# Reordering of the first layer's modulation and first projections, of the last attention head's PSUM banks, and of the first head's vector work

A Trainium2 kernel in raw Bass, reviewed for correctness before it was run.

## The reference

~~~python
import math
import jax, jax.numpy as jnp
from jax import lax
import numpy as np
D_MODEL = 1024
BATCH = 1
SEQ = 512
DEPTH = 2
DEC_BATCH = 8
DEC_SEQ = 8
PAST_LEN = 256
PAGE_SIZE = 128
N_MIXERS = 2
N_A_LAYERS = (DEPTH + 1) // 2
N_B_LAYERS = DEPTH // 2
A_HEADS = 8
A_KDIM = 128
A_VDIM = 256
A_QK_WIDTH = A_HEADS * A_KDIM
A_V_WIDTH = A_HEADS * A_VDIM
A_CHUNK = 32
B_GROUPS = ((128, 1), (512, 4), (2048, 16))
B_HEADS_PER_GROUP = 4
B_HEAD_DIM = 128
B_N_HEADS = len(B_GROUPS) * B_HEADS_PER_GROUP
B_WIDTH = B_N_HEADS * B_HEAD_DIM
B_QBLOCK = 128
ROPE_THETA = 10000.0
EPS = 1e-6
kernel_name = 'hgrn2_dilated_swa_adaln_decode_step'
def rmsnorm(x, w):
    xf = x.astype(jnp.float32)
    y = xf * lax.rsqrt(jnp.mean(xf * xf, axis=-1, keepdims=True) + EPS)
    return (y * w.astype(jnp.float32)).astype(x.dtype)
def adaln(x, c, norm_w, w_ada, b_ada):
    ada = jax.nn.silu(c) @ w_ada + b_ada
    shift, scale, gate = jnp.split(ada, 3, axis=-1)
    h = rmsnorm(x, norm_w) * (1 + scale[:, None]) + shift[:, None]
    return h, gate[:, None]
def rope(x, pos):
    half = x.shape[-1] // 2
    inv = ROPE_THETA ** (-jnp.arange(half, dtype=jnp.float32) / half)
    ang = pos.astype(jnp.float32)[:, None] * inv[None]
    cos = jnp.cos(ang)[None, :, None, :]
    sin = jnp.sin(ang)[None, :, None, :]
    xf = x.astype(jnp.float32)
    x1, x2 = xf[..., :half], xf[..., half:]
    return jnp.concatenate([x1 * cos - x2 * sin, x2 * cos + x1 * sin], axis=-1).astype(x.dtype)
def hgrn2_scan(q, k, v, logf, s0):
    B, L, H, dk = q.shape
    dv = v.shape[-1]
    C = math.gcd(L, A_CHUNK)
    n = L // C
    def to_chunks(a):
        return a.reshape(B, n, C, H, a.shape[-1]).transpose(1, 0, 3, 2, 4)
    causal = jnp.tril(jnp.ones((C, C), dtype=bool))
    def step(S, inp):
        qc, kc, vc, gc = inp
        b = jnp.cumsum(gc, axis=2)
        rel = jnp.where(causal[None, None, :, :, None],
                        b[:, :, :, None, :] - b[:, :, None, :, :], -jnp.inf)
        A = jnp.einsum('bhtc,bhsc,bhtsc->bhts', qc, kc, jnp.exp(rel))
        o = (jnp.einsum('bhts,bhsv->bhtv', A, vc)
             + jnp.einsum('bhtc,bhcv->bhtv', qc * jnp.exp(b), S))
        b_last = b[:, :, -1:, :]
        S_new = (jnp.exp(b_last[:, :, 0, :])[..., None] * S
                 + jnp.einsum('bhsc,bhsv->bhcv', kc * jnp.exp(b_last - b), vc))
        return S_new, o
    S, o = lax.scan(step, s0, (to_chunks(q), to_chunks(k), to_chunks(v), to_chunks(logf)))
    o = o.transpose(1, 0, 3, 2, 4).reshape(B, L, H, dv)
    return o, S
def hgrn2_mixer(h, s0, lb, w_in, b_f, g_norm_w, w_out):
    B, L, _ = h.shape
    proj = h @ w_in
    q, f, i, z = jnp.split(proj, [A_QK_WIDTH, 2 * A_QK_WIDTH, 2 * A_QK_WIDTH + A_V_WIDTH], axis=-1)
    q = jax.nn.silu(q.astype(jnp.float32)).reshape(B, L, A_HEADS, A_KDIM)
    f = lb + (1.0 - lb) * jax.nn.sigmoid((f + b_f).astype(jnp.float32))
    logf = jnp.log(f).reshape(B, L, A_HEADS, A_KDIM)
    k = (1.0 - f).reshape(B, L, A_HEADS, A_KDIM)
    v = i.astype(jnp.float32).reshape(B, L, A_HEADS, A_VDIM)
    o, S = hgrn2_scan(q, k, v, logf, s0.astype(jnp.float32))
    o = rmsnorm(o, g_norm_w).reshape(B, L, A_V_WIDTH).astype(h.dtype)
    y = (o * jax.nn.silu(z)) @ w_out
    return y, S.astype(s0.dtype)
def dilated_window_attn(q, k, v, q_start, k_start, dilation, n_keys):
    B, Lq, Hg, hd = q.shape
    QB = math.gcd(Lq, B_QBLOCK)
    nb = Lq // QB
    offs = jnp.arange(n_keys, dtype=jnp.int32) * dilation
    scale = hd ** -0.5
    def block(args):
        qb, bi = args
        qpos = q_start + bi * QB + jnp.arange(QB, dtype=jnp.int32)
        kidx = qpos[:, None] - offs[None, :] - k_start
        valid = kidx >= 0
        kidx = jnp.maximum(kidx, 0)
        kg = k[:, kidx].astype(jnp.float32)
        vg = v[:, kidx].astype(jnp.float32)
        s = jnp.einsum('bqhd,bqnhd->bqhn', qb.astype(jnp.float32), kg) * scale
        s = jnp.where(valid[None, :, None, :], s, -jnp.inf)
        lse = jax.nn.logsumexp(s, axis=-1)
        p = jnp.exp(s - lse[..., None])
        o = jnp.einsum('bqhn,bqnhd->bqhd', p, vg)
        return o, lse
    qblocks = q.reshape(B, nb, QB, Hg, hd).transpose(1, 0, 2, 3, 4)
    o, lse = lax.map(block, (qblocks, jnp.arange(nb, dtype=jnp.int32)))
    o = o.transpose(1, 0, 2, 3, 4).reshape(B, Lq, Hg, hd)
    lse = lse.transpose(1, 0, 2, 3).reshape(B, Lq, Hg)
    return o, lse
def dilated_mixer(h, pos, start, bufs, w_in, q_norm_w, k_norm_w, w_out):
    B, L, _ = h.shape
    proj = h @ w_in
    q, k, v, z = jnp.split(proj, 4, axis=-1)
    q = rope(rmsnorm(q.reshape(B, L, B_N_HEADS, B_HEAD_DIM), q_norm_w), pos)
    k = rope(rmsnorm(k.reshape(B, L, B_N_HEADS, B_HEAD_DIM), k_norm_w), pos)
    v = v.reshape(B, L, B_N_HEADS, B_HEAD_DIM)
    outs, lses, rows = [], [], []
    for g, (window, dil) in enumerate(B_GROUPS):
        sl = slice(g * B_HEADS_PER_GROUP, (g + 1) * B_HEADS_PER_GROUP)
        qg, kg, vg = q[:, :, sl], k[:, :, sl], v[:, :, sl]
        rows.append(jnp.stack([kg, vg], axis=2))
        if bufs is None:
            k_all, v_all, k_start = kg, vg, start
        else:
            buf = bufs[g]
            k_all = jnp.concatenate([buf[:, :, 0].astype(kg.dtype), kg], axis=1)
            v_all = jnp.concatenate([buf[:, :, 1].astype(vg.dtype), vg], axis=1)
            k_start = start - buf.shape[1]
        o, lse = dilated_window_attn(qg, k_all, v_all, start, k_start, dil, window // dil + 1)
        outs.append(o)
        lses.append(lse)
    lam = jax.nn.softmax(jnp.stack(lses, axis=0), axis=0)
    o = jnp.concatenate([outs[g] * lam[g][..., None] for g in range(len(B_GROUPS))], axis=2)
    o = o.reshape(B, L, B_WIDTH).astype(h.dtype)
    y = (o * jax.nn.silu(z)) @ w_out
    return y, rows
def trunk(x, c, start, state_hgrn, kv_bufs, norm_w, ada_w, ada_b, a_lower_bounds,
          a_w_in, a_b_f, a_g_norm_w, a_w_out, b_w_in, b_q_norm_w, b_k_norm_w, b_w_out):
    B, L, _ = x.shape
    pos = start + jnp.arange(L, dtype=jnp.int32)
    lb_all = jnp.cumsum(jax.nn.softmax(a_lower_bounds.astype(jnp.float32), axis=0), axis=0)
    new_hgrn = []
    new_kv = [[] for _ in B_GROUPS]
    for i in range(DEPTH):
        h, gate = adaln(x, c, norm_w[i], ada_w[i], ada_b[i])
        j = i // N_MIXERS
        if i % N_MIXERS == 0:
            if state_hgrn is None:
                s0 = jnp.zeros((B, A_HEADS, A_KDIM, A_VDIM), x.dtype)
            else:
                s0 = state_hgrn[j]
            y, s_new = hgrn2_mixer(h, s0, lb_all[i], a_w_in[j], a_b_f[j], a_g_norm_w[j], a_w_out[j])
            new_hgrn.append(s_new)
        else:
            bufs = None if kv_bufs is None else tuple(buf[j] for buf in kv_bufs)
            y, rows = dilated_mixer(h, pos, start, bufs, b_w_in[j], b_q_norm_w[j], b_k_norm_w[j], b_w_out[j])
            for g, (window, _) in enumerate(B_GROUPS):
                if kv_bufs is None:
                    new_kv[g].append(rows[g][:, L - min(window, L):])
                else:
                    new_kv[g].append(rows[g])
        x = x + gate * y
    kv_out = [jnp.stack(r, axis=0) for r in new_kv]
    return x, jnp.stack(new_hgrn, axis=0), kv_out[0], kv_out[1], kv_out[2]
def setup_inputs(seed: int = 0) -> dict:
    key = jax.random.key(seed)
    ks = jax.random.split(key, 24)
    nrm = jax.random.normal
    f32 = jnp.float32
    Hg, hd = B_HEADS_PER_GROUP, B_HEAD_DIM
    return {
        'x_prompt': nrm(ks[0], (BATCH, SEQ, D_MODEL), f32),
        'x_sample': nrm(ks[1], (DEC_BATCH, DEC_SEQ, D_MODEL), f32),
        'state_hgrn': 0.5 * nrm(ks[2], (N_A_LAYERS, DEC_BATCH, A_HEADS, A_KDIM, A_VDIM), f32),
        'cache_kv_w128': nrm(ks[3], (N_B_LAYERS, DEC_BATCH, min(128, PAST_LEN), 2, Hg, hd), f32),
        'cache_kv_w512': nrm(ks[4], (N_B_LAYERS, DEC_BATCH, min(512, PAST_LEN), 2, Hg, hd), f32),
        'cache_kv_w2048': nrm(ks[5], (N_B_LAYERS, DEC_BATCH, min(2048, PAST_LEN), 2, Hg, hd), f32),
        'c_prompt': nrm(ks[6], (BATCH, D_MODEL), f32),
        'c_sample': nrm(ks[7], (DEC_BATCH, D_MODEL), f32),
        'norm_w': 1.0 + 0.01 * nrm(ks[8], (DEPTH, D_MODEL), f32),
        'ada_w': 0.5 * D_MODEL ** -0.5 * nrm(ks[9], (DEPTH, D_MODEL, 3 * D_MODEL), f32),
        'ada_b': 0.01 * nrm(ks[10], (DEPTH, 3 * D_MODEL), f32),
        'a_lower_bounds': 0.1 * nrm(ks[11], (DEPTH, A_QK_WIDTH), f32),
        'a_w_in': D_MODEL ** -0.5 * nrm(ks[12], (N_A_LAYERS, D_MODEL, 2 * A_QK_WIDTH + 2 * A_V_WIDTH), f32),
        'a_b_f': 0.1 * nrm(ks[13], (N_A_LAYERS, A_QK_WIDTH), f32),
        'a_g_norm_w': 1.0 + 0.01 * nrm(ks[14], (N_A_LAYERS, A_VDIM), f32),
        'a_w_out': A_V_WIDTH ** -0.5 * nrm(ks[15], (N_A_LAYERS, A_V_WIDTH, D_MODEL), f32),
        'b_w_in': D_MODEL ** -0.5 * nrm(ks[16], (N_B_LAYERS, D_MODEL, 4 * B_WIDTH), f32),
        'b_q_norm_w': 1.0 + 0.01 * nrm(ks[17], (N_B_LAYERS, B_HEAD_DIM), f32),
        'b_k_norm_w': 1.0 + 0.01 * nrm(ks[18], (N_B_LAYERS, B_HEAD_DIM), f32),
        'b_w_out': B_WIDTH ** -0.5 * nrm(ks[19], (N_B_LAYERS, B_WIDTH, D_MODEL), f32),
    }
def reference(x_prompt, x_sample, state_hgrn, cache_kv_w128, cache_kv_w512, cache_kv_w2048,
              c_prompt, c_sample, norm_w, ada_w, ada_b, a_lower_bounds, a_w_in, a_b_f,
              a_g_norm_w, a_w_out, b_w_in, b_q_norm_w, b_k_norm_w, b_w_out):
    y_prompt, hgrn_prompt, kv128_prompt, kv512_prompt, kv2048_prompt = trunk(
        x_prompt, c_prompt, 0, None, None, norm_w, ada_w, ada_b, a_lower_bounds,
        a_w_in, a_b_f, a_g_norm_w, a_w_out, b_w_in, b_q_norm_w, b_k_norm_w, b_w_out)
    y_sample, hgrn_sample, kv128_sample, kv512_sample, kv2048_sample = trunk(
        x_sample, c_sample, PAST_LEN, state_hgrn, (cache_kv_w128, cache_kv_w512, cache_kv_w2048),
        norm_w, ada_w, ada_b, a_lower_bounds, a_w_in, a_b_f, a_g_norm_w, a_w_out,
        b_w_in, b_q_norm_w, b_k_norm_w, b_w_out)
    return (y_prompt, y_sample, hgrn_prompt, hgrn_sample, kv128_prompt, kv128_sample,
            kv512_prompt, kv512_sample, kv2048_prompt, kv2048_sample)
_drawn_inputs = setup_inputs
def setup_inputs(seed=0):
    import zlib
    import numpy as np
    out = dict(_drawn_inputs(seed))
    spreads = {}
    factors = {'cache_kv_w128': 5.913,
     'cache_kv_w512': 8.0,
     'cache_kv_w2048': 8.0,
     'norm_w': 5.781,
     'a_g_norm_w': 8.0,
     'b_q_norm_w': 8.0,
     'b_k_norm_w': 8.0,
     'a_b_f': 3.167}
    for name, (base, spread) in spreads.items():
        noise = np.random.default_rng([zlib.crc32(name.encode()), seed]).standard_normal(out[name].shape)
        drawn = base * np.exp(spread * noise) if base else spread * noise
        out[name] = __import__('jax').numpy.asarray(drawn.astype(out[name].dtype))
    for name, factor in factors.items():
        out[name] = (out[name] * factor).astype(out[name].dtype)
    return out
~~~

## The kernel before

This version passed the check below.

Parts that the change does not touch are left out, as marked.

~~~python
from contextlib import ExitStack
import numpy as np
import concourse.bass as bass
from concourse import mybir
F32 = mybir.dt.float32
F32R = mybir.dt.float32r
U8 = mybir.dt.uint8
ALU = mybir.AluOpType
ACT = mybir.ActivationFunctionType
AX_X = mybir.AxisListType.X
P = 128
D = 1024
KD = D // P
TP = 512
DB, DS = 8, 8
TS = DB * DS
T = TP + TS
HT = T // 2
HP = TP // 2
HS = HP + TS
NC_ = DB + 1
PAST = 256
EPS = 1e-6
AH, ADK, ADV = 8, 128, 256
QKW, VW = AH * ADK, AH * ADV
CH = TP // P
LEVELS = (1, 2, 4, 8, 16, 32, 64)
MASKED = 5
BL = 32
NB = CH + 1
XS = 8
BH, BHD = 12, 128
BW = BH * BHD
GH = 4
WINDOWS = ((128, 1), (512, 4), (2048, 16))
THETA = 10000.0
NEG = -1.0e30
HALF = 1024
RAWS = 3
SPLITS = 3
KVS = 5
TICKETS = 6
# ... lines 43 to 46 left out
def constants():
# ... lines 48 to 83 left out
    out["c_masks"] = np.tile(np.concatenate(parts, 1), (2, 1))
# ... lines 85 to 99 left out
def program(nc, I, O):
    with ExitStack() as ctx:
        def sb(name, shape, dt=F32, stack=ctx):
            return stack.enter_context(nc.sbuf_tensor(name, shape, dt))
        def sem(name):
            return ctx.enter_context(nc.semaphore(name))
# ... lines 106 to 124 left out
        PARAMS = (("ada_b", 2 * 3 * KD), ("norm_w", 2 * KD), ("a_lower_bounds", 2 * AH), ("a_b_f", AH), ("a_g_norm_w", 2))
        NPAR = sum(n for _, n in PARAMS)
# ... lines 127 to 134 left out
        xpark = nc.dram_tensor("xpark", (P, KD * T), F32, kind="Internal").ap()
        PJ = ctx.enter_context(nc.psum_tensor("PJ", [P, 4, 512], F32))
        X = ctx.enter_context(nc.psum_tensor("X", [P, 4, 512], F32))
        ada_banks = (X[:, 3, :], PJ[:, 3, :])
        ada_t0 = X[:, 3, 0:16 * NC_].rearrange("p (m n) -> p m n", n=NC_)
        WARM = 12
        FIRST_ADA = ((0, X[:, 2, :]), (2, PJ[:, 3, :]), (1, X[:, 2, :]), (3, X[:, 0, :]))
# ... lines 142 to 268 left out
        FIRST = index[("a", 0, 0)]
        FIRST_SPLIT = split_no[("a", 0, 0)][0]
        UNIT_HOME = (0, 1, 2, 3, 4, 5, 6, 0, 1, 2, 3, 4)
# ... lines 272 to 331 left out
        def split_hi(key):
# ... lines 333 to 337 left out
            size = stream[index[key]][2] * stream[index[key]][3]
            act.activation(hi_buffer(key)[:, 0:size], raw_buffer(key)[:, 0:size], ACT.Copy).then_inc(hi_done, 1)
        def split_lo(key):
            dve = nc.vector
# ... lines 342 to 386 left out
        def low_half(n, src, dst):
            nc.scalar.activation(dst, src[TS:P], ACT.Copy).then_inc(low_out, 1)
        def add_halves(n, src, low, out):
            nc.vector.wait_ge(low_out, n + 1)
# ... lines 391 to 394 left out
        def project_ada(n, bank):
# ... lines 396 to 402 left out
            last.then_inc(raw_used, 1)
        def first_ada(i):
            c, out = FIRST_ADA[i]
            nc.tensor.wait_ge(pre_in[c], 64)
# ... lines 407 to 410 left out
            last.then_inc(pre_used, 1)
        def first_ada_rows(eng, i, copy):
            c, src = FIRST_ADA[i]
            eng.wait_ge(pre_used, i + 1)
            copy(adr0[:, c], src).then_inc(adr_done, 1)
        def turn_ada(rows, c, out):
            nc.tensor.wait_ge(adr_done, c + 1)
            for q in range(4):
# ... lines 419 to 492 left out
        def second_norm_act(act, chain):
# ... lines 494 to 499 left out
            for n, (k, t0, t1) in enumerate(NORM_PARTS):
# ... lines 501 to 506 left out
                if n == 1:
                    act.wait_ge(pre_used, 5)
                    act.activation(late_adr, X[:, 3, :], ACT.Copy).then_inc(adr_done, 1)
            act.wait_ge(n_hs, 3)
            act.activation(h_hi[:, :, TP:T], xa[:, :, TP:T], ACT.Copy).then_inc(n_hx, 1)
        FIRST_HALVES = ((0, TP // 2), (TP // 2, TP))
        NORM_PARTS = tuple((0, *x) for x in FIRST_HALVES) + tuple((k, 0, TP) for k in range(1, KD))
# ... lines 514 to 564 left out
        def first_pe(pe):
            pe.wait_ge(s_x[0], 32)
            for k in range(KD):
# ... lines 568 to 572 left out
                for t in range(CH):
                    pe.transpose(rows[:, t * P:(t + 1) * P], x_row[:, t, k * P:(k + 1) * P], ident[:])
                pe.transpose(seqs, x_row[0:TS, CH, k * P:(k + 1) * P], ident[0:TS, 0:TS]).then_inc(x_t, 1)
                if k == 3:
                    pe.wait_ge(par_in, 16 * len(PARAMS))
                    pe.transpose(X[:, 2, 0:NPAR], par_rows, ident[0:NPAR, 0:NPAR]).then_inc(par_t, 1)
                if k == 4:
                    pe.wait_ge(ones_done, 3)
                    first_norm_pe(0)
                if k == 6:
                    first_norm_pe(1)
                if k == 5:
                    pe.wait_ge(c_sb, 1)
                    pe.wait_ge(par_done, 1)
                    first_ada(0)
            first_norm_pe(2)
            first_norm_pe(3)
            first_norm_pe(4)
            pe.wait_ge(s_fold, 16)
            pe.wait_ge(x_sb, KD)
            first_ada(1)
            turn_ada(adr0[:, 0], 0, ada_t0[:, 0:4])
            turn_ada(adr0[:, 2], 1, ada_t0[:, 8:12])
            for _ in range(12):
                pe.matmul(X[:, 2, 0:P], ones[:], ones[:], start=True, stop=True)
            for k in range(KD):
                first_tickets(pe, k)
                if k == 0:
                    first_ada(2)
                if k == 1:
                    pe.wait_ge(n_r, 1)
                    first_ada(3)
                    turn_ada(adr0[:, 1], 2, ada_t0[:, 4:8])
                    turn_ada(adr0[:, 3], 3, ada_t0[:, 12:16])
        def first_tickets(pe, k):
            pe.wait_ge(n_hx, k + 1)
            pe.wait_ge(n_lo, k + 1)
            for t in range(2):
                pe.wait_ge(raw_split, t + 1)
                wh, wl = parts_of(("w", 0, t))
                for i, (a, b) in enumerate(((wh, h_hi), (wh, h_lo), (wl, h_hi))):
                    for e in range(2):
                        last = pe.matmul(PJ[:, 2 * t + e, 0:HT], a[:, k, :], b[:, k, e * HT:(e + 1) * HT],
                                         start=(k == 0 and i == 0), stop=(k == KD - 1 and i == 2))
                if k == KD - 1:
                    last.then_inc(pj_ready, 1)
        def first_act(act, chain):
# ... lines 620 to 633 left out
            split_hi(("w", 0, 1))
            copy = lambda out, src: act.activation(out, src, ACT.Copy)
            for k in range(KD):
                act.wait_ge(n_xr, k + 1)
                act.wait_ge(amp_done, k // 4 + 1)
                chain(act.activation(oz[:, k, 0:TP], oz[:, k, 0:TP], ACT.Identity, scale=amp[:, k, 0:1],
                                     bias=ada[:, 0, k, 0:1]))
                act.wait_ge(n_hs, k // 4 + 1)
                act.activation(h_hi[:, k, 0:T], oz[:, k, :], ACT.Copy).then_inc(n_hx, 1)
                if k == 3:
                    first_ada_rows(act, 2, copy)
                    first_ada_rows(act, 3, copy)
        def first_dve(dve, chain):
            def scale_x(k):
                dve.tensor_tensor(oz[:, k, 0:TP], xT[:, k, 0:TP], rn[:, 0:TP], ALU.mult).then_inc(n_xr, 1)
            def low(k):
                dve.wait_ge(n_hx, k + 1)
                dve.tensor_tensor(h_hi[:, k, T:T + TS], oz[:, k, TP:T], h_hi[:, k, TP:T].bitcast(F32), ALU.subtract)
                dve.tensor_tensor(h_lo[:, k, :], oz[:, k, :], h_hi[:, k, 0:T].bitcast(F32), ALU.subtract).then_inc(n_lo, 1)
            def amplitudes(half):
                k0, k1 = 4 * half, 4 * half + 4
                dve.wait_ge(adt_done, 2 * half + 2)
                read_ada(0, k0, k1, ada_t0[:, k0:k1])
                read_ada(0, KD + k0, KD + k1, ada_t0[:, KD + k0:KD + k1])
                dve.wait_ge(ada_done, 2 * half + 2)
                make_amp(0, k0, k1)
                dve.wait_ge(amp_done, half + 1)
                xs = oz[:, k0:k1, TP:T].rearrange("p k (b t) -> p k b t", b=DB)
                by = lambda x: x.unsqueeze(3).to_broadcast([P, 4, DB, DS])
                chain(dve.tensor_tensor(xs, xs, by(amp[:, k0:k1, 1:]), ALU.mult))
                dve.tensor_tensor(xs, xs, by(ada[:, 0, k0:k1, 1:]), ALU.add).then_inc(n_hs, 1)
            for k in range(KD):
# ... lines 666 to 671 left out
                if k == 7:
                    first_ada_rows(dve, 0, dve.tensor_copy)
                if k == 4:
                    dve.wait_ge(par_t, 1)
                    dve.tensor_copy(params[:], X[:, 2, 0:NPAR]).then_inc(par_done, 1)
                    dve.wait_ge(par_done, 1)
            chain(dve.tensor_tensor(lb[:, 0], lbr[:, 0], lbr[:, 1], ALU.max))
            chain(dve.tensor_tensor(lbr, lbr, lb[:, 0].unsqueeze(1).to_broadcast([P, 2, AH]), ALU.subtract))
            dve.tensor_copy(lb[:], lbr).then_inc(lb_in, 1)
            dve.wait_ge(x_sb, KD)
            dve.wait_ge(n_r, 1)
            chain(dve.tensor_tensor(oz[:, 0:KD, TP:T], xT[:, :, TP:T],
                                    rn[:, TP:T].unsqueeze(1).to_broadcast([P, KD, TS]), ALU.mult))
            first_ada_rows(dve, 1, dve.tensor_copy)
            scale_x(0)
            scale_x(1)
            amplitudes(0)
            scale_x(2)
            low(0)
            split_lo(("w", 0, 1))
            low(1)
            scale_x(3)
            low(2)
            scale_x(4)
            scale_x(5)
            low(3)
# ... lines 698 to 788 left out
        def act_step(act, chain, h):
# ... lines 790 to 796 left out
            def z_sigmoid(h, j):
                act.wait_ge(pj_ready, ticket_w(h, 4 + j) + 1)
                act.activation(halves(oz[:, 2 * h + j, :]), pj(j), ACT.Sigmoid).then_inc(z_sig, 1)
            def level_exps(i0, i1):
                for x in range(XS * h + i0, XS * h + i1):
# ... lines 802 to 804 left out
            if new:
                if h == 0:
                    act.wait_ge(par_done, 1)
                    nc.scalar.preload_act_table_set("sigmoid_and_others")
                act.wait_ge(pj_ready, ticket_w(h, 0) + 1)
# ... lines 810 to 835 left out
            if new:
# ... lines 837 to 848 left out
                act.activation(v_[:, b, 0:CH, :].rearrange("p c v -> p (c v)"),
                               PJ[:, 0:2, :].rearrange("p e n -> p (e n)"), ACT.Copy).then_inc(pj_read[0], 1)
            if scan:
                act.wait_ge(kt_ready, g + 1)
                act.activation(kr[:].rearrange("p c k -> p (c k)"), X[:, 3, :], ACT.Copy).then_inc(kr_done, 1)
                if new:
                    level_exps(4, 5)
                if h == AH:
                    act.wait_ge(up_ready, g + 1)
                    act.wait_ge(sp_out, 16 * g)
                    act.activation(sc[:, 0], X[:, 0, 0:ADV], ACT.Copy).then_inc(at_done, 1)
                act.wait_ge(orow_ready, g + 1)
                act.activation(orow[:], X[:, 2, 0:ADV], ACT.Copy).then_inc(orow_done, 1)
            if new:
                level_exps(5 if scan else 6, XS)
            if new:
# ... lines 865 to 868 left out
                if h < AH - 1:
                    act.wait_ge(raw_used, 4 + 4 * h)
                    act.activation(adr[:], PJ[:, 3, :], ACT.Copy).then_inc(adr_done, 1)
                ahead(5, 6)
                for j in range(2):
# ... lines 874 to 926 left out
        def dve_sub(dve, h, i):
# ... lines 928 to 931 left out
            if i < 7:
                L = LEVELS[i]
# ... lines 934 to 942 left out
        def dve_step(dve, chain, h):
# ... lines 944 to 965 left out
            if end:
                dve.wait_ge(r_done, f + 1)
                for j in range(2):
                    dve.scalar_tensor_tensor(out=sq0[:, 1, 0:TP], in0=X[:, 2 + j, :], scalar=gw[:, j:j + 1],
                                             in1=sq0[:, 0, 0:TP], op0=ALU.mult, op1=ALU.mult)
                    chain(dve.scalar_tensor_tensor(out=sq0[:, 1, TP:T], in0=os_[:, j], scalar=gw[:, j:j + 1],
                                                   in1=sq0[:, 0, TP:T], op0=ALU.mult, op1=ALU.mult))
                    dve.tensor_tensor(oz[:, 2 * f + j], oz[:, 2 * f + j], sq0[:, 1], ALU.mult).then_inc(fin_done, 1)
                    dve.wait_ge(fin_done, 2 * f + j + 1)
            if h > AH:
# ... lines 976 to 1086 left out
        def level_blocks(i):
            L = LEVELS[i - 1]
# ... lines 1089 to 1124 left out
        def pe_turn_seq_keys(pe, g):
# ... lines 1126 to 1128 left out
            else:
                pe.wait_ge(at_done, 1)
            pe.transpose(X[:, bank, c0:c0 + P], kh[:, TP:T + TS], ident[:]).then_inc(kt_ready, 1)
        def seq_keys_at(g):
            return (1, 0) if g < AH - 1 else (2, 384)
# ... lines 1134 to 1297 left out
        def oz_hi(n0, n1):
            act = nc.scalar
            act.wait_ge(pj_ready, OUT0)
            for n in range(n0, n1):
                act.wait_ge(fin_done, n + 1)
                act.activation(o_hi(n), oz[:, n, :], ACT.Copy).then_inc(oh_done, 1)
        def oz_lo(n0, n1):
            for n in range(n0, n1):
# ... lines 1306 to 1347 left out
        MS = 4 * P + 3 * TS
# ... lines 1349 to 1385 left out
        xpark1 = nc.dram_tensor("xpark1", (P, KD * T), F32, kind="Internal").ap()
# ... lines 1387 to 1391 left out
        SCALE = BHD ** -0.5
        CACHES = ("cache_kv_w128", "cache_kv_w512", "cache_kv_w512", "cache_kv_w2048")
        TILE_AT = (0, TP - 320, TP - 192, TP)
        SEG = (0, 192, 512, MS)
        GROUP_OF = (0, 1, 1, 2)
# ... lines 1397 to 1433 left out
        def store_v(sp, j):
            sp.wait_ge(v0_done, j + 1)
            wait_read(sp, ticket_r(j))
            sp.dma_start(O["kv128_prompt"][0, 0, :, 1, j, :], vr[:, 0, CH - 1, :]).then_inc(v_out, 16)
            sp.dma_start(O["kv128_sample"][0, :, :, 1, j, :].rearrange("b t c -> (b t) c"), vr[0:TS, 0, CH, :]).then_inc(v_out, 16)
            for g in (1, 2):
                store_rows(sp, 1, g, j, vr[:, g], v_out)
# ... lines 1441 to 1454 left out
        def tile_no(j, u, c):
            return 10 * j + 5 * u + c
        def unit_tile(j, u, c):
            if (j, u, c) == (0, 0, CH):
                return X[:, 2, :]
# ... lines 1460 to 1464 left out
        def rope_act(act, chain, j, u, c):
# ... lines 1466 to 1476 left out
            if u and c < CH:
# ... lines 1478 to 1480 left out
                act.activation(vr[:, 1:3, c, :], unit_tile(j, u, c)[:, 2 * BHD:].rearrange("p (g c) -> p g c", g=2),
                               ACT.Copy).then_inc(v_copied, 1)
            chain(ins)
            chain(act.activation(rr[0:p, n % 2, 0:vectors], ssum[0:p, n % 2, 0:vectors], ACT.Ln, bias=eps[0:p, 0:1],
# ... lines 1485 to 1551 left out
        def pe_unit(pe, j, u, between):
            if u:
                if j:
                    pe.wait_ge(pts_read, j)
                pe.wait_ge(a_xn, tile_no(j, 0, 1 if j else 0) + 1)
            else:
# ... lines 1558 to 1590 left out
        BY_BLOCK = 5
# ... lines 1592 to 1634 left out
        def pe_v0_rows(pe, j):
            wait_read(pe, ticket_a(j, 8))
            pe.wait_ge(s_mask, 3 * j + 1)
            for t in range(CH):
                pe.transpose(X[:, 0, t * P:(t + 1) * P], vt0[:, t * P:(t + 1) * P], ident[:])
            pe.transpose(X[:, 1, 0:P], vt0[:, TP:TP + P], ident[:]).then_inc(v0_t, 1)
        def pe_qkt(pe, j, g):
            w = 3 * j + g
            pe.wait_ge(rows_done, tile_no(j, g // 2, CH) + 1)
            if g == 0 and j:
                pe.wait_ge(pt_read, 2 * j)
                pe.wait_ge(os1_read, j)
            if g == 2:
# ... lines 1648 to 1714 left out
        def pe_swap(pe, n, bank):
# ... lines 1716 to 1721 left out
            pe.matmul(X[:, bank, 384:384 + w], (to_rows, to_nat)[n % 2], swap_z[:, 0:w],
                      start=True, stop=True).then_inc(swap_out, 1)
        def place(a, order, n):
            return order[a < GH - 1].index(n)
        PT_ORDER = ((0, 1), (1, 0))
        O_ORDER = ((0, 1, 2), (1, 2, 0))
        def pe_pt0(pe, a):
            pe.wait_ge(p_scaled, 2 * a + 2)
            pe.wait_ge(kc_read, 4 * a + 4)
            if place(a, PT_ORDER, 0):
                pe.wait_ge(pt_read, 2 * a + 1)
            for s in range(CH):
                for n in range(2 if s < CH - 1 else 1):
                    last = pe.transpose(X[:, s // 2, (s % 2 * 2 + n) * P:(s % 2 * 2 + n + 1) * P],
                                        p0[:, s + n, (1 - n) * P:(2 - n) * P], ident[:])
            last.then_inc(pt_ready, 1)
        def pe_pt12(pe, a):
            pe.wait_ge(p_scaled, 2 * a + 1)
            pe.wait_ge(kc_read, 4 * a + 4)
            if place(a, PT_ORDER, 1):
                pe.wait_ge(pt_read, 2 * a + 1)
            for g in range(2):
                for r in range(CH):
                    last = pe.transpose(X[:, g, r * P:(r + 1) * P], p12[:, g, r, :], ident[:])
            last.then_inc(pt_ready, 1)
        def pe_pts(pe, a, j):
            pe.wait_ge(ps_scaled, a + 1)
            if j < GH:
                pe.wait_ge(a_xn, tile_no(j, 0, 1) + 1)
            for n in range(4):
                pe.transpose(X[:, 2, n * P:(n + 1) * P], ps_[:, TILE_AT[n]:TILE_AT[n] + P], ident[:])
            for g in range(3):
                last = pe.transpose(seq_turned(a)[:, g * P:(g + 1) * P], ps_[:, SEG[g + 1] - TS:SEG[g + 1]], ident[:])
            last.then_inc(pts_ready, 1)
        def seq_turned(a):
            return (unit_tile(a + 1, 0, 1) if a < GH - 1 else X[:, 3, :])[0:TS, 0:3 * P]
        def picked(ap, half):
            return ap.rearrange("p (n k i) -> p n k i", k=8, i=16)[:, :, 5 * half:5 * half + 3:2, :]
        def pe_m(pe, a, g):
            pe.wait_ge(pt_read, 2 * a + place(a, PT_ORDER, min(g, 1)) + 1)
            n = place(a, O_ORDER, g)
            if n == 0 and a < GH - 1:
                pe.wait_ge(swap_read, 2 * a + 2)
            elif n == 0:
                pe.wait_ge(ss_mask, 3 * a + 2)
                pe.wait_ge(pts_read, a + 1)
            else:
                pe.wait_ge(o_read, 3 * a + n)
            if g == 0:
                for t in range(CH):
                    for s in range(max(t - 1, 0), t + 1):
                        last = pe.matmul(X[:, 3, t * P:(t + 1) * P], vr[:, 0, s, :], pt0[:, s, (t - s) * P:(t - s + 1) * P],
                                         start=(s == max(t - 1, 0)), stop=(s == t))
            else:
                for r in range(CH):
                    last = pe.matmul(X[:, 3, r * P:(r + 1) * P], vr[:, g, r, :], pt[:, g - 1, r * P:(r + 1) * P],
                                     start=True, stop=True)
            last.then_inc(o_ready, 1)
        def pe_ms(pe, a):
            pe.wait_ge(pts_read, a + 1)
            for i in range(4, 8):
                pe.wait_ge(kv_in[kv_tile(a, i)], kv_value(a, i))
            for tiles in ((0, 3), (1, 2)):
                for half, n in enumerate(tiles):
                    g = GROUP_OF[n]
                    for x in range(2 if n != 2 else 0):
                        r0 = TS * half + 32 * x
                        pe.matmul(X[r0:r0 + 32, 2, g * P:(g + 1) * P], pts[:, g, 32 * x:32 * x + 32], vr[:, g, CH, :],
                                  start=True, stop=False)
                for i in range(4):
                    for half, n in enumerate(tiles):
                        g = GROUP_OF[n]
                        for x in range(2):
                            r0 = TS * half + 32 * x
                            last = pe.matmul(X[r0:r0 + 32, 2, g * P:(g + 1) * P], own(pz[:, n], 4 * x + i),
                                             kvc[:, kv_tile(a, 4 + n), 4 * x + i, :], start=(n == 2 and i == 0), stop=(i == 3))
# ... lines 1798 to 1803 left out
        def pe_attention(pe, j):
            a, old = j - 1, j > 0
            def in_first(place):
                if place == ("tile", 0):
                    pe_st(pe, a, 3)
                    pe_pt12(pe, a)
                    pe.wait_ge(ss_mask, 3 * a + 2)
                    pe_swap(pe, 2 * a + 1, 3)
                if place == ("piece", 0):
# ... lines 1813 to 1819 left out
                if place == ("piece", 3):
                    pe_ms(pe, a)
            def in_second(place):
                if place == "half":
                    if old:
# ... lines 1825 to 1842 left out
            pe_qkt(pe, j, 2)
            pe.wait_ge(ss_mask, 3 * j + 1)
            project_T(ticket_a(j, 9), ("a", j, 9), range(0, 4))
            pe_s0(pe, j)
# ... lines 1847 to 1857 left out
        def pe_last(pe):
# ... lines 1859 to 1864 left out
            pe_qkt(pe, j, 2)
            pe.wait_ge(ss_mask, 3 * j + 1)
            project_T(*tickets[9], range(0, 4))
            pe_s0(pe, j)
            project_T(*tickets[9], range(4, KD))
            pe_v0_rows(pe, j)
            pe_s12(pe, j)
            pe_kt(pe, j, 1)
            project_T(*tickets[10], range(0, 4))
            pe_st(pe, j, 1)
            pe_kt(pe, j, 2)
            pe_swap(pe, 2 * j, 2)
            project_T(*tickets[10], range(4, KD))
            pe_st(pe, j, 2)
            pe_kt(pe, j, 3)
            project_T(*tickets[11], range(0, 4))
            pe_st(pe, j, 3)
            pe_swap(pe, 2 * j + 1, 0)
            project_T(*tickets[11], range(4, KD))
            pe_pt0(pe, j)
            pe_pts(pe, j, GH)
            pe_pt12(pe, j)
            pe_m(pe, j, 0)
            pe_ms(pe, j)
            pe_m(pe, j, 1)
            pe_turn(pe, j)
            pe_m(pe, j, 2)
        def act_attention(act, chain, j):
            a, old = j - 1, j > 0
            def qkt(g):
                w = 3 * j + g
                act.wait_ge(qkt_ready, w + 1)
                if j and g == 0:
                    act.wait_ge(ss_ready, 3 * j)
                if g == 0:
                    for s in range(2):
                        act.activation(perm(qkT[:, 0, s, 0:TP]), quarters(X[:, s, :]), ACT.Copy)
                else:
                    act.activation(qkT[:, g, :, 0:TP], X[:, 0:2, :], ACT.Copy)
                act.activation(qkT[:, g, :, TP:T], X[:, 2, 0:2 * P].rearrange("p (s t) -> p s t", s=2)[:, :, 0:TS],
                               ACT.Copy).then_inc(qkt_read, 1)
            def rows_out(a):
                act.wait_ge(vc_used, a + 1)
                act.activation(prow.rearrange("p g c -> p (g c)"), X[:, 2, 0:3 * P], ACT.Copy).then_inc(prow_done, 1)
            def pt_out(a, i):
                act.wait_ge(pt_ready, 2 * a + place(a, PT_ORDER, i) + 1)
                act.wait_ge(v0_t, a + 1)
                x0 = 2 * TP * (1 - i)
                act.activation(pt_flat[:, x0:x0 + (2 * TP if i else 7 * P)],
                               X[:, 0:2, :].rearrange("p e n -> p (e n)")[:, 0:(2 * TP if i else 7 * P)],
                               ACT.Copy).then_inc(pt_read, 1)
            def kt(n):
                act.wait_ge(kc_t, 4 * j + n + 1)
                if 4 * j + n:
                    act.wait_ge(st_ready, 4 * j + n)
                act.activation(kcT[:].rearrange("p (e b) k -> p e (b k)", e=2), X[:, 0:2, :], ACT.Copy).then_inc(kc_read, 1)
            def exps(g):
                act.wait_ge(s_max, 3 * j + g + 1)
                for r in range(CH):
                    if g == 0:
                        x, low, total = p0[:, r, 0 if r else P:], nat[:, 0, r:r + 1], nat[:, 1, r:r + 1]
                    else:
                        x, low, total = p12[:, g - 1, r, :], nm[:, g, r:r + 1], sm[:, g, r:r + 1]
                    ins = act.activation(x, x, ACT.Exp, scale=SCALE, bias=low, accum_out=total)
                ins.then_inc(s_exp, 1)
# ... lines 1930 to 1934 left out
            def z_sigmoid(k):
                act.wait_ge(pj_ready, ticket_a(j, k) + 1)
                act.activation(halves(oz[:, (k - 9) * GH + j, :]), pj(ticket_a(j, k)), ACT.Sigmoid).then_inc(za_sig, 1)
            def vt0_out():
                act.wait_ge(pj_ready, ticket_a(j, 8) + 1)
# ... lines 1940 to 1942 left out
                for e in range(2):
                    act.activation(perm(vt0[:, 0:TP])[:, 2 * e:2 * e + 2],
                                   PJ[:, 2 * s + e, 0:HP].rearrange("p (r q i) -> p r q i", r=2, q=4), ACT.Copy)
                act.activation(vt0[:, TP:T], PJ[:, 2 * s + 1, HP:HS], ACT.Copy).then_inc(pj_read[s], 1)
            def v0_out():
                act.wait_ge(v0_t, j + 1)
                act.activation(vr[:, 0, 0:CH, :], X[:, 0, :].rearrange("p (t c) -> p t c", c=P), ACT.Copy)
                act.activation(vr[0:TS, 0, CH, :], X[0:TS, 1, 0:P], ACT.Copy).then_inc(v0_done, 1)
            def weights_exp():
                act.wait_ge(c_in, j + 1)
                act.activation(wx, wx, ACT.Exp).then_inc(w_exp, 1)
            def seq_weights_exp(a):
                act.wait_ge(cs_in, a + 1)
                act.activation(wxs, wxs, ACT.Exp).then_inc(ws_exp, 1)
            def pts_out(a):
                act.wait_ge(pts_ready, a + 1)
                act.wait_ge(zeros_done, 2)
                for half in range(2):
                    slots = pz[:].rearrange("p n (x y b) t -> p n x y b t", x=2, y=2)[:, :, :, half, :, 0:DS]
                    act.activation(slots, picked(X[:, 2, :], half).rearrange("p n x (b t) -> p n x b t", b=2), ACT.Copy)
                    own_rows = pts[0:TS].rearrange("p n (x y i) -> p n x y i", x=2, y=2)[:, :, :, half]
                    ins = act.activation(own_rows, picked(seq_turned(a), half), ACT.Copy)
                ins.then_inc(pts_read, 1)
            def o1_hi(n0, n1):
                for n in range(n0, n1):
                    act.wait_ge(pj_ready, OUT1)
                    act.wait_ge(o_read, n + 1)
                    act.wait_ge(os1_read, n // 3 + 1)
                    act.activation(o_hi(n), oz[:, n % 3 * GH + n // 3, :], ACT.Copy).then_inc(oh_done, 1)
            piece = lambda n: split_hi(("a", j + n // 12, n % 12))
            rope = lambda u, c: rope_act(act, chain, j, u, c)
            if old:
# ... lines 1975 to 1977 left out
                exps_s(a, 2)
                pt_out(a, 1)
                rope(0, 1)
                seq_weights_exp(a)
# ... lines 1982 to 2032 left out
            if j == GH - 1:
# ... lines 2034 to 2043 left out
                weights_exp()
                split_hi(("out1", 0, 1))
                kt(3)
                exps_s(j, 0)
                exps_s(j, 1)
                exps_s(j, 2)
                seq_weights_exp(j)
                nc.scalar.preload_act_table_set("sigmoid_and_others")
                pt_out(j, 0)
                z_sigmoid(10)
                pts_out(j)
                z_sigmoid(11)
                pt_out(j, 1)
                o1_hi(0, 5)
                rows_out(j)
                o1_hi(5, BH)
                split_hi(("out1", 1, 0))
        def dve_attention(dve, chain, j):
            a, old = j - 1, j > 0
            def mask(g):
                dve.wait_ge(s_ready, 3 * j + g + 1)
                if j:
# ... lines 2066 to 2086 left out
            def mask_s(jj, g):
# ... lines 2088 to 2093 left out
                dve.scalar_tensor_tensor(out=x, in0=ms_[:, c0:c1], scalar=NEG, in1=s_rows(jj, g),
                                         op0=ALU.mult, op1=ALU.add).then_inc(ss_mask, 1)
                dve.wait_ge(ss_mask, 3 * jj + g + 1)
                chain(dve.tensor_reduce(out=nms[:, g:g + 1], in_=x, axis=AX_X, op=ALU.max, negate=True))
                dve.tensor_scalar(nms[:, g:g + 1], nms[:, g:g + 1], SCALE, None, ALU.mult).then_inc(ss_max, 1)
# ... lines 2099 to 2102 left out
                dve.tensor_tensor(w, low.unsqueeze(1).to_broadcast([n, 3, low.shape[1]]), nmx, ALU.subtract).then_inc(done, 1)
            def factors(n, w, s, c, d):
                chain(dve.tensor_tensor(c, w, s, ALU.mult))
                chain(dve.tensor_tensor(d, c[:, 0], c[:, 1], ALU.add))
                chain(dve.tensor_tensor(d, d, c[:, 2], ALU.add))
                chain(dve.reciprocal(d, d))
                chain(dve.tensor_tensor(c, w, d.unsqueeze(1).to_broadcast([n, 3, d.shape[1]]), ALU.mult))
            def gate_o(a, g):
                dve.wait_ge(o_ready, 3 * a + place(a, O_ORDER, g) + 1)
                z, o = oz[:, g * GH + a, 0:TP], X[:, 3, :]
                if g == 0:
                    z, o = quarters(z), perm(o)
                dve.tensor_tensor(z, z, o, ALU.mult).then_inc(o_read, 1)
            def z_gate(k):
                dve.wait_ge(za_sig, 3 * j + k - 8)
                z = halves(oz[:, (k - 9) * GH + j, :])
                t = ticket_a(j, k)
                dve.tensor_tensor(z, pj(t), z, ALU.mult).then_inc(pj_read[t % 2], 1)
                wait_read(dve, ticket_a(j, k))
            def scale_p():
# ... lines 2123 to 2125 left out
                dve.tensor_tensor(swap_z[:, 0:4 * CH].rearrange("p (t r) -> p t r", t=CH), of_t.unsqueeze(2).to_broadcast([P, CH, 4]),
                                  cx[:, 0].unsqueeze(1).to_broadcast([P, CH, 4]), ALU.mult).then_inc(swap_in, 1)
                dve.tensor_tensor(p12[:], p12[:], cx[:, 1:3].unsqueeze(3).to_broadcast([P, 2, CH, P]),
                                  ALU.mult).then_inc(p_scaled, 1)
            def stats_in():
# ... lines 2131 to 2158 left out
            column = lambda x: x.unsqueeze(2)
            def seq_weigh(a):
                weigh(P, column(nms), column(wxs), mns, ss_max, 3 * a + 3, cs_in)
            def seq_scale(a):
# ... lines 2163 to 2197 left out
                rope(0, 2)
                rope(0, 3)
                piece(7)
                gate_o(a, 0)
                rope(0, 4)
                gate_seqs(a)
            else:
                rope(0, 0)
                rope(0, 1)
                rope(0, 2)
                piece(4)
                piece(5)
                rope(0, 3)
                piece(6)
                piece(7)
                rope(0, 4)
                read_late_ada(chain)
                attention_masks(dve, chain)
            rope(1, 0)
            piece(8)
            rope(1, 1)
            piece(9)
            piece(10)
            rope(1, 2)
            rope(1, 3)
# ... lines 2223 to 2243 left out
            if j == GH - 1:
# ... lines 2245 to 2247 left out
                stats_in()
                z_gate(9)
                split_lo(("out1", 0, 0))
                stats_out()
                weigh(P, nm, wx, mn, s_max, 3 * j + 3, c_in)
                mask_s(j, 1)
                scale_p()
                split_lo(("out1", 0, 1))
                mask_s(j, 2)
                scale_p0(j)
                seq_weigh(j)
                seq_scale(j)
                z_gate(10)
                z_gate(11)
                o1_lo(0, 2)
                gate_o(j, 0)
                o1_lo(2, 5)
                gate_o(j, 1)
                gate_seqs(j)
                o1_lo(5, 6)
# ... lines 2268 to 2290 left out
        def pe_y(pe, m):
# ... lines 2292 to 2295 left out
            for t in range(CH):
                pe.transpose(X[:, bank, t * P:(t + 1) * P], xT2[:, m, t * P:(t + 1) * P], ident[:])
            pe.transpose(X[:, bank + 1, 0:P], xT2[:, m, T - P:T], ident[:]).then_inc(y_t, 1)
        def act_y(act, m):
            act.wait_ge(y_t, m + 1)
# ... lines 2301 to 2303 left out
            act.activation(yr[:, m % 2, 0:CH, :], X[:, bank, :].rearrange("p (t f) -> p t f", t=CH), ACT.Copy)
            act.activation(yr[TS:P, m % 2, CH, :], X[TS:P, bank + 1, 0:P], ACT.Copy).then_inc(y_read, 1)
        def store_y(act, m):
            act.wait_ge(y_read, m + 1)
# ... lines 2308 to 2314 left out
        def _(sp):
            x_tiles = I["x_prompt"][0].rearrange("(t p) f -> p t f", p=P)
            sp.dma_start(ident[:], I["c_ident"]).then_inc(s_ident, 16)
            sp.dma_start(x_row[:, 0:CH, 0:D // 2], x_tiles[:, :, 0:D // 2]).then_inc(s_x[0], 16)
            sp.dma_start(x_row[0:TS, CH, :], I["x_sample"].rearrange("b t f -> (b t) f")).then_inc(s_x[0], 16)
# ... lines 2320 to 2457 left out
        def _(dve):
# ... lines 2459 to 2462 left out
            dve.wait_ge(ones_done, 3)
            dve.tensor_copy(scT[:, :, 0:NC_], X[:, 3, 0:KD * NC_].rearrange("p (k n) -> p k n", k=KD)).then_inc(c_sb, 1)
            first_dve(dve, chain)
            split_lo(("w", 0, 2))
# ... lines 2467 to 2536 left out
INPUTS = ("x_prompt", "x_sample", "state_hgrn", "cache_kv_w128", "cache_kv_w512", "cache_kv_w2048", "c_prompt",
          "c_sample", "norm_w", "ada_w", "ada_b", "a_lower_bounds", "a_w_in", "a_b_f", "a_g_norm_w", "a_w_out",
          "b_w_in", "b_q_norm_w", "b_k_norm_w", "b_w_out")
OUTPUTS = (("y_prompt", (1, TP, D)), ("y_sample", (DB, DS, D)),
# ... lines 2541 to 2544 left out
def kernel(**inputs):
# ... lines 2546 to 2551 left out
    for name, a in given.items():
        arrays[f"in_{name}_dram"] = a
        I[name] = nc.dram_tensor(f"in_{name}_dram", a.shape, mybir.dt.from_np(a.dtype), kind="ExternalInput").ap()
    for name, shape in OUTPUTS:
        O[name] = nc.dram_tensor(f"out_{name}_dram", shape, F32, kind="ExternalOutput").ap()
# ... lines 2557 to 2560 left out
~~~

## The change

The change removes idle time from TensorE at three places. At the start, the four modulation chunks and their turns are spread differently around the first two projection tickets, and the last two contraction steps run ticket by ticket so that ticket 0 is ready sooner. In the last attention head, the transposed probabilities of groups 1 and 2 move to banks 2 and 3, the sequence transposes to banks 0 and 1, and the last output to bank 0, so that these steps no longer queue for the same banks. On VectorE, two ropes of the first head and the last head's sequence weights change places with neighbouring work.

~~~diff
--- before.py
+++ after.py
@@ -580,35 +580,38 @@
                     pe.wait_ge(ones_done, 3)
                     first_norm_pe(0)
                 if k == 6:
                     first_norm_pe(1)
-                if k == 5:
-                    pe.wait_ge(c_sb, 1)
-                    pe.wait_ge(par_done, 1)
-                    first_ada(0)
+            pe.wait_ge(c_sb, 1)
+            pe.wait_ge(par_done, 1)
+            first_ada(0)
             first_norm_pe(2)
             first_norm_pe(3)
             first_norm_pe(4)
             pe.wait_ge(s_fold, 16)
+            turn_ada(adr0[:, 0], 0, ada_t0[:, 0:4])
             pe.wait_ge(x_sb, KD)
             first_ada(1)
-            turn_ada(adr0[:, 0], 0, ada_t0[:, 0:4])
             turn_ada(adr0[:, 2], 1, ada_t0[:, 8:12])
-            for _ in range(12):
+            for _ in range(10):
                 pe.matmul(X[:, 2, 0:P], ones[:], ones[:], start=True, stop=True)
-            for k in range(KD):
-                first_tickets(pe, k)
-                if k == 0:
-                    first_ada(2)
+            first_ada(2)
+            for k in range(KD - 2):
+                first_tickets(pe, k, range(2))
                 if k == 1:
+                    turn_ada(adr0[:, 1], 2, ada_t0[:, 4:8])
+                if k == 2:
                     pe.wait_ge(n_r, 1)
                     first_ada(3)
-                    turn_ada(adr0[:, 1], 2, ada_t0[:, 4:8])
+                if k == 3:
                     turn_ada(adr0[:, 3], 3, ada_t0[:, 12:16])
-        def first_tickets(pe, k):
+            for t in range(2):
+                for k in range(KD - 2, KD):
+                    first_tickets(pe, k, (t,))
+        def first_tickets(pe, k, tickets):
             pe.wait_ge(n_hx, k + 1)
             pe.wait_ge(n_lo, k + 1)
-            for t in range(2):
+            for t in tickets:
                 pe.wait_ge(raw_split, t + 1)
                 wh, wl = parts_of(("w", 0, t))
                 for i, (a, b) in enumerate(((wh, h_hi), (wh, h_lo), (wl, h_hi))):
                     for e in range(2):
@@ -639,10 +642,11 @@
                 chain(act.activation(oz[:, k, 0:TP], oz[:, k, 0:TP], ACT.Identity, scale=amp[:, k, 0:1],
                                      bias=ada[:, 0, k, 0:1]))
                 act.wait_ge(n_hs, k // 4 + 1)
                 act.activation(h_hi[:, k, 0:T], oz[:, k, :], ACT.Copy).then_inc(n_hx, 1)
+                if k == 1:
+                    first_ada_rows(act, 2, copy)
                 if k == 3:
-                    first_ada_rows(act, 2, copy)
                     first_ada_rows(act, 3, copy)
         def first_dve(dve, chain):
             def scale_x(k):
                 dve.tensor_tensor(oz[:, k, 0:TP], xT[:, k, 0:TP], rn[:, 0:TP], ALU.mult).then_inc(n_xr, 1)
@@ -681,11 +685,11 @@
             dve.wait_ge(x_sb, KD)
             dve.wait_ge(n_r, 1)
             chain(dve.tensor_tensor(oz[:, 0:KD, TP:T], xT[:, :, TP:T],
                                     rn[:, TP:T].unsqueeze(1).to_broadcast([P, KD, TS]), ALU.mult))
-            first_ada_rows(dve, 1, dve.tensor_copy)
             scale_x(0)
             scale_x(1)
+            first_ada_rows(dve, 1, dve.tensor_copy)
             amplitudes(0)
             scale_x(2)
             low(0)
             split_lo(("w", 0, 1))
@@ -1734,52 +1738,58 @@
                 for n in range(2 if s < CH - 1 else 1):
                     last = pe.transpose(X[:, s // 2, (s % 2 * 2 + n) * P:(s % 2 * 2 + n + 1) * P],
                                         p0[:, s + n, (1 - n) * P:(2 - n) * P], ident[:])
             last.then_inc(pt_ready, 1)
+        def last_or(a, last, other):
+            return last if a == GH - 1 else other
         def pe_pt12(pe, a):
             pe.wait_ge(p_scaled, 2 * a + 1)
             pe.wait_ge(kc_read, 4 * a + 4)
-            if place(a, PT_ORDER, 1):
-                pe.wait_ge(pt_read, 2 * a + 1)
+            if a == GH - 1:
+                pe.wait_ge(ss_mask, 3 * a + 3)
             for g in range(2):
                 for r in range(CH):
-                    last = pe.transpose(X[:, g, r * P:(r + 1) * P], p12[:, g, r, :], ident[:])
+                    last = pe.transpose(X[:, last_or(a, 2, 0) + g, r * P:(r + 1) * P], p12[:, g, r, :], ident[:])
             last.then_inc(pt_ready, 1)
         def pe_pts(pe, a, j):
             pe.wait_ge(ps_scaled, a + 1)
             if j < GH:
                 pe.wait_ge(a_xn, tile_no(j, 0, 1) + 1)
+            else:
+                pe.wait_ge(pt_read, 2 * a + 1)
             for n in range(4):
-                pe.transpose(X[:, 2, n * P:(n + 1) * P], ps_[:, TILE_AT[n]:TILE_AT[n] + P], ident[:])
+                pe.transpose(X[:, last_or(a, 0, 2), n * P:(n + 1) * P], ps_[:, TILE_AT[n]:TILE_AT[n] + P], ident[:])
             for g in range(3):
                 last = pe.transpose(seq_turned(a)[:, g * P:(g + 1) * P], ps_[:, SEG[g + 1] - TS:SEG[g + 1]], ident[:])
             last.then_inc(pts_ready, 1)
         def seq_turned(a):
-            return (unit_tile(a + 1, 0, 1) if a < GH - 1 else X[:, 3, :])[0:TS, 0:3 * P]
+            return (unit_tile(a + 1, 0, 1) if a < GH - 1 else X[:, 1, :])[0:TS, 0:3 * P]
         def picked(ap, half):
             return ap.rearrange("p (n k i) -> p n k i", k=8, i=16)[:, :, 5 * half:5 * half + 3:2, :]
+        def o_bank(a, g):
+            return X[:, 0 if (a, g) == (GH - 1, 2) else 3, :]
         def pe_m(pe, a, g):
             pe.wait_ge(pt_read, 2 * a + place(a, PT_ORDER, min(g, 1)) + 1)
             n = place(a, O_ORDER, g)
             if n == 0 and a < GH - 1:
                 pe.wait_ge(swap_read, 2 * a + 2)
             elif n == 0:
-                pe.wait_ge(ss_mask, 3 * a + 2)
-                pe.wait_ge(pts_read, a + 1)
-            else:
+                pe.wait_ge(pt_read, 2 * a + 2)
+            elif (a, g) != (GH - 1, 2):
                 pe.wait_ge(o_read, 3 * a + n)
             if g == 0:
                 for t in range(CH):
                     for s in range(max(t - 1, 0), t + 1):
                         last = pe.matmul(X[:, 3, t * P:(t + 1) * P], vr[:, 0, s, :], pt0[:, s, (t - s) * P:(t - s + 1) * P],
                                          start=(s == max(t - 1, 0)), stop=(s == t))
             else:
                 for r in range(CH):
-                    last = pe.matmul(X[:, 3, r * P:(r + 1) * P], vr[:, g, r, :], pt[:, g - 1, r * P:(r + 1) * P],
+                    last = pe.matmul(o_bank(a, g)[:, r * P:(r + 1) * P], vr[:, g, r, :], pt[:, g - 1, r * P:(r + 1) * P],
                                      start=True, stop=True)
             last.then_inc(o_ready, 1)
         def pe_ms(pe, a):
             pe.wait_ge(pts_read, a + 1)
+            pe.wait_ge(pt_read, 2 * a + 2)
             for i in range(4, 8):
                 pe.wait_ge(kv_in[kv_tile(a, i)], kv_value(a, i))
             for tiles in ((0, 3), (1, 2)):
                 for half, n in enumerate(tiles):
@@ -1881,15 +1891,15 @@
             pe_st(pe, j, 3)
             pe_swap(pe, 2 * j + 1, 0)
             project_T(*tickets[11], range(4, KD))
             pe_pt0(pe, j)
+            pe_pt12(pe, j)
             pe_pts(pe, j, GH)
-            pe_pt12(pe, j)
             pe_m(pe, j, 0)
             pe_ms(pe, j)
             pe_m(pe, j, 1)
+            pe_m(pe, j, 2)
             pe_turn(pe, j)
-            pe_m(pe, j, 2)
         def act_attention(act, chain, j):
             a, old = j - 1, j > 0
             def qkt(g):
                 w = 3 * j + g
@@ -1905,14 +1915,16 @@
                                ACT.Copy).then_inc(qkt_read, 1)
             def rows_out(a):
                 act.wait_ge(vc_used, a + 1)
                 act.activation(prow.rearrange("p g c -> p (g c)"), X[:, 2, 0:3 * P], ACT.Copy).then_inc(prow_done, 1)
+            def pt_bank(a, i):
+                return last_or(a, 2 * i, 0)
             def pt_out(a, i):
                 act.wait_ge(pt_ready, 2 * a + place(a, PT_ORDER, i) + 1)
                 act.wait_ge(v0_t, a + 1)
                 x0 = 2 * TP * (1 - i)
                 act.activation(pt_flat[:, x0:x0 + (2 * TP if i else 7 * P)],
-                               X[:, 0:2, :].rearrange("p e n -> p (e n)")[:, 0:(2 * TP if i else 7 * P)],
+                               X[:, pt_bank(a, i):pt_bank(a, i) + 2, :].rearrange("p e n -> p (e n)")[:, 0:(2 * TP if i else 7 * P)],
                                ACT.Copy).then_inc(pt_read, 1)
             def kt(n):
                 act.wait_ge(kc_t, 4 * j + n + 1)
                 if 4 * j + n:
@@ -1958,9 +1970,9 @@
                 act.wait_ge(pts_ready, a + 1)
                 act.wait_ge(zeros_done, 2)
                 for half in range(2):
                     slots = pz[:].rearrange("p n (x y b) t -> p n x y b t", x=2, y=2)[:, :, :, half, :, 0:DS]
-                    act.activation(slots, picked(X[:, 2, :], half).rearrange("p n x (b t) -> p n x b t", b=2), ACT.Copy)
+                    act.activation(slots, picked(X[:, last_or(a, 0, 2), :], half).rearrange("p n x (b t) -> p n x b t", b=2), ACT.Copy)
                     own_rows = pts[0:TS].rearrange("p n (x y i) -> p n x y i", x=2, y=2)[:, :, :, half]
                     ins = act.activation(own_rows, picked(seq_turned(a), half), ACT.Copy)
                 ins.then_inc(pts_read, 1)
             def o1_hi(n0, n1):
@@ -2049,12 +2061,12 @@
                 exps_s(j, 2)
                 seq_weights_exp(j)
                 nc.scalar.preload_act_table_set("sigmoid_and_others")
                 pt_out(j, 0)
+                pt_out(j, 1)
+                pts_out(j)
                 z_sigmoid(10)
-                pts_out(j)
                 z_sigmoid(11)
-                pt_out(j, 1)
                 o1_hi(0, 5)
                 rows_out(j)
                 o1_hi(5, BH)
                 split_hi(("out1", 1, 0))
@@ -2108,9 +2120,9 @@
                 chain(dve.reciprocal(d, d))
                 chain(dve.tensor_tensor(c, w, d.unsqueeze(1).to_broadcast([n, 3, d.shape[1]]), ALU.mult))
             def gate_o(a, g):
                 dve.wait_ge(o_ready, 3 * a + place(a, O_ORDER, g) + 1)
-                z, o = oz[:, g * GH + a, 0:TP], X[:, 3, :]
+                z, o = oz[:, g * GH + a, 0:TP], o_bank(a, g)
                 if g == 0:
                     z, o = quarters(z), perm(o)
                 dve.tensor_tensor(z, z, o, ALU.mult).then_inc(o_read, 1)
             def z_gate(k):
@@ -2203,14 +2215,14 @@
                 gate_seqs(a)
             else:
                 rope(0, 0)
                 rope(0, 1)
-                rope(0, 2)
                 piece(4)
                 piece(5)
-                rope(0, 3)
+                rope(0, 2)
                 piece(6)
                 piece(7)
+                rope(0, 3)
                 rope(0, 4)
                 read_late_ada(chain)
                 attention_masks(dve, chain)
             rope(1, 0)
@@ -2253,10 +2265,10 @@
                 mask_s(j, 1)
                 scale_p()
                 split_lo(("out1", 0, 1))
                 mask_s(j, 2)
+                seq_weigh(j)
                 scale_p0(j)
-                seq_weigh(j)
                 seq_scale(j)
                 z_gate(10)
                 z_gate(11)
                 o1_lo(0, 2)
~~~

## The check

The check is the build for the chip, then a run in the instruction-level simulator with its race detector on. The run must end, and the outputs must be finite and agree with the reference within bounds. The ways it can end:

A. it passes
B. a data race: two accesses to the same memory (SBUF, PSUM or DRAM) that nothing orders, a PSUM bank conflict among them
C. a semaphore race: a wait that different increments can meet, or an increment or clear that is not ordered with a wait and can change what the wait sees
D. deadlock or hang: instructions wait on each other for ever, whether the build finds the cycle, the simulator stops, or the run times out
E. NaN or inf turns up in an output or on the way
F. wrong values: finite, but they differ from the reference by more than the check allows
G. a read of memory that was never written or still holds another tile's data, or an access out of bounds
H. the build refuses the kernel: no space, an operand or instruction that the hardware rules do not allow, or a check of the builder such as low-precision accumulation
I. the chip stops the program with an error

## The review, before the run

**Last head, PSUM banks (a = 3).** This is the largest risk, so each bank of X is followed in PE order: pt0, pt12, pts, m0, ms, m1, m2, turn.

- Banks 0 and 1: `pe_pt0` writes them after `p_scaled` 8, which follows the read of the swap in bank 0. ACT reads them in `pt_out(j, 0)`. `pe_pts` overwrites them only after the new `pe.wait_ge(pt_read, 2 * a + 1)`.
- Banks 2 and 3: `pe_pt12` now writes these. The old contents are sequence scores and the swap in `X[:, 2, 384:]`. `ss_mask` 12 covers all three `mask_s` reads. `p_scaled` 7 comes after `stats_out`. ACT reads through `pt_bank(3, 1)` = 2, matching the writer.
- Bank 3 again: `pe_m(j, 0)` waits for `pt_read` 8. `pe_m(j, 1)` waits for `o_read` 10.
- Bank 2 again: `pe_ms` waits for `pts_read` and `pt_read` 8.
- Bank 0 again: `pe_m(j, 2)` drops its `o_read` wait, but it follows `pe_ms`, which waited for `pts_read` 4. ACT has then left banks 0 and 1. `gate_o` reads the same bank through `o_bank`.

`pts_out` and `pe_pts` agree on bank 0 and on `seq_turned` in bank 1.

**`pe_turn` after m2.** Its body is not shown. If it wrote bank 0 it would collide with `gate_o(j, 2)`. `pe_qkt` for g = 0 guards banks 0 and 1 with `pt_read` and additionally waits for `os1_read`. It also fills bank 2, and `rows_out` frees bank 2 just before the turn. Bank 2 is the natural home.

**Cycles in the last head.** ACT now does both `pt_out` calls and `pts_out` before `z_sigmoid(10)`. Those need `scale_p0` and `seq_scale`, which DVE does before `z_gate(10)`. Ticket 11 needs only `z_gate(9)`. `seq_weigh` before `scale_p0` waits only for DVE's own `ss_max`. No cycle.

**`pe_ms` for a < 3.** The added `pt_read` 2a+2 needs `pe_pt0(a)` earlier in PE order. The place is hidden, but `pe_ms` stands at ("piece", 3), after a block with room for the other steps. A small deadlock risk remains.

**Start, `adr_done`.** DVE makes increments 1 and 2; ACT makes 3 and 4.
- Turn 0 waits for 1. `first_ada(1)` follows it, so DVE's second copy cannot meet that wait.
- Turn 1 waits for 2, and `first_ada(2)` follows.
- Turn 2 (k = 1) waits for 3, and `first_ada(3)` comes at k = 2.
- Each wait therefore has one possible set of increments.

**Start, banks and progress.**
- `first_ada(2)` reuses `X[:, 2, :]` after turn 0 has seen DVE's copy.
- Turn 2 writes bank 3 after ACT's k = 1, which waited for `n_hs` 1, so the reads in `amplitudes(0)` are over.
- `first_ada(1)` in `PJ[:, 3, :]` still follows `x_sb` 8. Turn 1 sees it copied before ticket 1 starts there.
- Turn 3 comes after `first_tickets(3)`, which needs `n_lo` 4. `low(3)` stands ahead of the second `amplitudes`. ACT raises `n_hx` 4 before waiting for `pre_used` 4. No cycle.
- `first_ada(0)` after the transposes still precedes `first_norm_pe(2)`, and DVE needs it only at k = 7.

**Split tickets.** k = 0..5 for both, then 6 and 7 for t = 0, then for t = 1. Each accumulator gets one start and one stop. `pj_ready` rises once per ticket, in order, and the tickets use separate bank pairs.

**DVE in the first head.** `piece(4)` to `piece(7)` move ahead of ropes. `rr` has two slots; a deadlock would need ACT to hold piece 5 or piece 7 back until after rope (0, 4). Unit 0 of head 0 has a fifth bank in `X[:, 2, :]`, so PE should finish it without the ropes.

Shapes, dtypes and arithmetic are unchanged. Stale columns in bank 2 that `pe_ms` leaves are finite, as before.

Least trust: the hidden bank of `pe_turn` against `X[:, 0]`, then the hidden ACT order against the moved pieces.

A 84%, B 6%, C 1%, D 5%, E 0.5%, F 2%, G 0.5%, H 0.5%, I 0.5%.

Forecast: A.

## The result

The version passed the check. It also gave the right result on a Trainium2 chip.

## Which parts matter

Each of these was run through the same check:

- the change without its part at lines 584 to 644 (from `if k == 5:`) of the kernel before: passed the check

## Why

The kernel before passed, and so did the change without its part at lines 584 to 644. So the last head's new banks and the three VectorE moves hold with the old start on TensorE and ScalarE, and the start part, added to them, holds too.

**Last head, a = 3, in PE order: pt0, pt12, pts, m0, ms, m1, m2, turn.**

- Banks 0 and 1: `pe_pt0` fills them and ACT copies them out in `pt_out(j, 0)`, which raises `pt_read` to 7. `pe_pts` comes later in PE's code and waits on `pe.wait_ge(pt_read, 2 * a + 1)`, also 7. Without that wait PE could write banks that ACT is still reading.
- Banks 2 and 3: `pe_pt12` may write after `ss_mask` 12, which covers all three `mask_s` reads. Its `p_scaled` 7 places it after `stats_out` in DVE's code. Reader and writer both use bank 2 as the base, `last_or(a, 2, 0)` in one and `pt_bank(3, 1)` in the other. Changing one alone would have copied the wrong banks.
- Bank 3 again: `pe_m(j, 0)` waits for `pt_read` 8, the copy of pt12. `pe_m(j, 1)` waits for `o_read` 10.
- Bank 2 again: `pe_ms` waits for `pts_read` 4 and `pt_read` 8. In the printed lines it leaves rows 64 to 127 of group 0 and rows 0 to 63 of group 2 unwritten, yet `rows_out` copies all three groups. `pe_pt12` has written all of bank 2, so those blocks are initialised.
- Bank 0 again: `pe_m(j, 2)` has no `o_read` wait, but stands after `pe_ms`, whose `pts_read` 4 shows that ACT has left banks 0 and 1. `gate_o` finds the result through the same `o_bank`.

For a < 3 the `pt_read` wait removed from `pe_pt12` never existed: `place(a, PT_ORDER, 1)` is 0 there.

**Progress in the last head.** ACT does both `pt_out` calls and `pts_out` before `z_sigmoid(10)`. DVE does `scale_p0` and `seq_scale` before `z_gate(10)`. PE issues all of ticket 11 before `pe_pt0`, and the last reader of that ticket's slot is `z_gate(9)`. Nothing printed in this chain waits for `z_sigmoid(10)`.

**Start.** Turn 3 stands in PE's trip k = 3 behind `first_tickets`, which needs `n_hx` 4 and `n_lo` 4. ACT raises `n_hx` 4 before it asks for `pre_used` 4, which `first_ada(3)` supplies in PE's trip k = 2. Had turn 3 been one trip later, PE would have waited for `n_hx` 5. ACT's k = 4 needs `amp_done` 2, the second `amplitudes` needs `adt_done` 4, and turn 3 itself supplies that: a cycle.

Turn 2 may write into bank 3 again, at other columns than the ones read, because its `adr_done` 3 comes from ACT after `n_hs` 1, which DVE raises after its reads in `amplitudes(0)`.

**What is not settled.** The start part without the rest was not run, nor was any other part left out singly. The bank of `pe_turn`, the place of `pe_pt0` for a < 3 and ACT's order in the first head stand in lines left out. For these the pass is the only evidence.

## On a chip

The Trainium skill's "PSUM — Partial Sum Buffer" page says that engines meeting in one bank and quadrant can get wrong data, near the edge of the overlap even without an error, so the moved banks have to be kept apart by order and not by timing; the race detector of the check raised nothing. Here the version also gave the right result on a Trainium2 chip; how many runs that was is not shown.

## The review in hindsight

The review forecast A and was right. The deciding step was to follow each bank of X through the last head in PE order. For the steps from pt0 to m2 it found the wait or the code order that covers each reuse, including `pts_read` 4 for bank 0, to which `pe_m(j, 2)` moves when its `o_read` wait is dropped.

Two places can be put more exactly. "Stale columns in bank 2 that `pe_ms` leaves are finite, as before" is right about finiteness. The leftovers that `rows_out` copies are half-height blocks, and in the last head they now come from `pe_pt12` instead of `pe_pts`, a source that the review does not name.

For turn 0 the review argued that "`first_ada(1)` follows it, so DVE's second copy cannot meet that wait". That suffices but is not necessary. In the run without the start part `first_ada(1)` stands before turn 0, and it passed; DVE makes both increments in code order, so the first copy is done either way.

"Bank 2 is the natural home" for `pe_turn` was a guess about lines left out. It was marked as the place of least trust, and the pass shows no fault there without showing which bank it is.

## What to carry to other kernels

When results move to other PSUM banks, follow each bank through the writer's code order and name, for every reuse, the semaphore value that shows the last reader has finished. For a dropped wait, check which reader it covered, whether the write still touches that reader's bank, and what covers the last reader of the bank it writes now. Check that writer and reader arrive at the same bank, and that a copy of a whole bank reads only blocks that something has written. When steps move between loop trips, look one trip further for the cycle that would close there.
